# A change to a kernel

A Trainium2 kernel in Tile for eight cores. Each change is traced through the code before it is run; then its result is given, and at the end why.

## The inputs

From the reference program:

~~~python
D_MODEL = 1024
BATCH = 1
SEQ = 1024
DEPTH = 1
N_MEM = 256
ATTN_HEADS = 8
ATTN_KV_HEADS = 2
ATTN_HEAD_DIM = 64
ATTN_WIDTH = ATTN_HEADS * ATTN_HEAD_DIM
ATTN_KV_WIDTH = ATTN_KV_HEADS * ATTN_HEAD_DIM
WINDOW = 128
BLOCK = 128
RET_HEADS = 4
RET_HEAD_DIM = 128
RET_WIDTH = RET_HEADS * RET_HEAD_DIM
RET_CHUNK = 128
MIX_WIDTH = ATTN_WIDTH + RET_WIDTH
IN_COLS = ATTN_WIDTH + 2 * ATTN_KV_WIDTH + 4 * RET_WIDTH
XA_HEADS = 4
XA_HEAD_DIM = D_MODEL // XA_HEADS
D_FF = -(-(8 * D_MODEL) // (3 * 256)) * 256
ROPE_THETA = 10000.0
EPS = 1e-6
kernel_name = "hybrid_swa_retention_memxattn_block"
_drawn_inputs = setup_float32
def setup_float32(seed: int = 0) -> dict:
    key = jax.random.key(0)
    ks = jax.random.split(key, 24)
    f32 = jnp.float32
    def w(k, shape, fan_in):
        return jax.random.normal(k, shape, f32) * (fan_in ** -0.5)
    def gain(k, n):
        return 1.0 + 0.05 * jax.random.normal(k, (DEPTH, n), f32)
    base = 1.0 - jnp.exp2(-5.0 - jnp.arange(RET_HEADS, dtype=f32))
    base_logit = jnp.log(base / (1.0 - base))
    return {
        "x": jax.random.normal(ks[0], (BATCH, SEQ, D_MODEL), f32),
        "mem": jax.random.normal(ks[1], (BATCH, N_MEM, D_MODEL), f32),
        "norm_mix_pre": gain(ks[2], D_MODEL),
        "norm_mix_post": gain(ks[3], D_MODEL),
        "w_in": w(ks[4], (DEPTH, D_MODEL, IN_COLS), D_MODEL),
        "attn_sink": 0.5 * jax.random.normal(ks[5], (DEPTH, ATTN_HEADS), f32),
        "attn_out_norm": gain(ks[6], ATTN_WIDTH),
        "ret_decay_fwd": base_logit[None] + 0.1 * jax.random.normal(ks[7], (DEPTH, RET_HEADS), f32),
        "ret_decay_bwd": base_logit[None] + 0.1 * jax.random.normal(ks[8], (DEPTH, RET_HEADS), f32),
        "ret_gn": gain(ks[9], RET_WIDTH),
        "w_out": w(ks[10], (DEPTH, MIX_WIDTH, D_MODEL), MIX_WIDTH),
        "norm_xa_pre": gain(ks[11], D_MODEL),
        "norm_xa_post": gain(ks[12], D_MODEL),
        "norm_mem": gain(ks[13], D_MODEL),
        "xa_wq": w(ks[14], (DEPTH, D_MODEL, D_MODEL), D_MODEL),
        "xa_wkv": w(ks[15], (DEPTH, D_MODEL, 2 * D_MODEL), D_MODEL),
        "xa_wo": w(ks[16], (DEPTH, D_MODEL, D_MODEL), D_MODEL),
        "norm_ffn_pre": gain(ks[17], D_MODEL),
        "norm_ffn_post": gain(ks[18], D_MODEL),
        "ffn_w_gu": w(ks[19], (DEPTH, D_MODEL, 2 * D_FF), D_MODEL),
        "ffn_w_down": w(ks[20], (DEPTH, D_FF, D_MODEL), D_FF),
    }
def setup_float32(seed=0):
    import zlib
    import numpy as np
    out = dict(_drawn_inputs(seed))
    spreads = {}
    factors = {'attn_sink': 8.0, 'ret_gn': 2.868}
    for name, (base, spread) in spreads.items():
        noise = np.random.default_rng([zlib.crc32(name.encode()), seed]).standard_normal(out[name].shape)
        drawn = base * np.exp(spread * noise) if base else spread * noise
        out[name] = __import__('jax').numpy.asarray(drawn.astype(out[name].dtype))
    for name, factor in factors.items():
        out[name] = (out[name] * factor).astype(out[name].dtype)
    return out
def setup_inputs():
    return {k: jnp.asarray(v).astype(jnp.bfloat16) for k, v in setup_float32(0).items()}
~~~

## The kernel

This version passes the check below. Parts that the changes do not touch are left out, as marked.

~~~python
import numpy as np
import ml_dtypes
import concourse.bass as bass
from concourse import mybir
from concourse.libnrt import (
    PhysicalAddress,
    get_dma_mask_from_physical,
    logical_to_physical_core_id,
)
BF = mybir.dt.bfloat16
F32 = mybir.dt.float32
ACT = mybir.ActivationFunctionType
OP = mybir.AluOpType
AX = mybir.AxisListType
POOL = mybir.EngineType.Pool
GROUP = [list(range(8))]
NEG = -30000.0
EPS = 1e-6
WINDOW = 3
def input_shard_spec():
    return {
        "x": (None, "core_a", None),
        "ffn_w_down": (None, "hbm", None),
    }
def half_table():
# ... lines 26 to 29 left out
    for half in range(2):
        pos = np.arange(half * 512, half * 512 + 512, dtype=np.float32)
        for n, d in enumerate((64, 128)):
# ... lines 33 to 35 left out
            out[half, :, n * 1024 : n * 1024 + 512] = np.tile(np.cos(ang), (reps, 1))
            out[half, :, n * 1024 + 512 : n * 1024 + 1024] = np.tile(np.sin(ang), (reps, 1))
# ... lines 38 to 63 left out
def core_of(arm, rank):
    base = arm.logical - arm.logical % 8
    phys = logical_to_physical_core_id((base + rank) % 128, int(arm) // 128, trn_type="TRN2")
    pa = PhysicalAddress.from_phys(phys)
    assert pa.rid == arm.pa.rid
    return pa, get_dma_mask_from_physical(arm.pa.phys % 128, phys)
def split_mask(mask, parts, k):
    engines = [e for e in range(16) if mask >> e & 1]
    n = len(engines) // parts
    return sum(1 << e for e in engines[k * n : (k + 1) * n])
def point_to_point(tc, cc, plan):
    for arm in tc.SwitchCoreId([POOL], n=256):
        rank = arm.logical % 8
        transfers = []
        for peer, share, shares, pieces in plan(rank):
            pa, mask = core_of(arm, peer)
            transfers.append(
                bass.RemoteDMATransfer(
                    dma_engine_mask=split_mask(mask, shares, share),
                    pieces=[
                        ([src], [bass.Dst(dst, rid=pa.rid, pnc=pa.pnc, write_sem=cc.sems[0].sem)])
                        for src, dst in pieces
                    ],
                )
            )
        cc.remote_dma_fused(transfers)
def kernel(tc, ins, outs):
    nc = tc.nc
    out = outs[0]
    V, S, G, T, SP = nc.vector, nc.scalar, nc.gpsimd, nc.tensor, nc.sync
    d_half = nc.inline_tensor(half_table().astype(ml_dtypes.bfloat16), name="half_tab")
    d_cb = nc.inline_tensor(const_table().astype(ml_dtypes.bfloat16), name="const_b")
    NC = const_table().shape[1]
# ... lines 97 to 107 left out
    ):
        def wt(name, shape, dt=BF, tag=None):
            return W.tile(shape, dt, name=name, tag=tag or name)
        after = mybir.DependencyInfo(mybir.DependencyClass.Sync, mybir.DependencyReason.DATA)
        bulk = []
        def load(dst, src):
            inst = SP.dma_start(out=dst, in_=src)
            if len(bulk) >= WINDOW:
                tc.add_manual_dep(inst.ins, bulk[-WINDOW].ins.name, after, reason="bulk window")
            bulk.append(inst)
        vr = wt("vr", [8, 128])
        S.dma_start(out=vr[:], in_=ins["norm_mix_pre"][0, :].rearrange("(k p) -> k p", p=128))
# ... lines 120 to 124 left out
        S.dma_start(out=cb[:], in_=d_cb[:, :])
        ident, rotA, rotR, mL, mR = (cb[:, n * 128 : (n + 1) * 128] for n in range(5))
        w_in = ins["w_in"][0].rearrange("(k p) c -> p k c", p=128)
        w1 = wt("w1", [128, 8, 832], tag="wo")
        htab = wt("htab", [128, 2308], tag="x2")
        def part(n, dst):
            SP.dma_start(out=w1[:, :, dst : dst + 128], in_=w_in[:, :, bass.ds(i4 * 128 + (768 + 512 * n), 128)])
        SP.dma_start(out=w1[:, :, 0:128], in_=w_in[:, :, bass.ds(i4 * 128, 128)])
# ... lines 133 to 154 left out
        load(wkv[:, :, 128:256], w_kv[:, :, bass.ds(pid * 128 + 1024, 128)])
        def big(name, src, k, cols, tag=None):
            t = wt("w_" + name, [128, k, cols], tag=tag)
            view = src.rearrange("(k p) c -> p k c", p=128)
            for a in range(k):
                load(t[:, a, :], view[:, a, :])
            return t
        w_out = big("out", ins["w_out"][0], 8, 1024, tag="wout")
        x_own = wt("x_own", [128, 1024])
        load(x_own[:], ins["x"][0, bass.ds(i4 * 128, 128), :])
        nwb = {}
        def rowvec(name):
            nwb[name] = wt("b_" + name, [128, 1024])
            load(nwb[name][:], ins[name][0:1, :].broadcast_to([128, 1024]))
        rowvec("norm_mix_post")
        wgu = wt("wgu", [128, 8, 2, 1408])
        gu = ins["ffn_w_gu"][0].rearrange("(k p) c -> p k c", p=128)
        def load_gu(lo, n):
            for part_ in range(2):
                for k in range(0, 8, 2):
                    load(
                        wgu[:, k : k + 2, part_, lo : lo + n],
                        gu[:, k : k + 2, bass.ds(par * 1408 + (2816 * part_ + lo), n)],
                    )
        wq_b = big("q1", ins["xa_wq"][0, 512:1024, :], 4, 1024, tag="wqb")
        load_gu(0, 384)
        S.preload_act_table_set("natural_log_exp_and_others")
        zero = wt("zero", [128, 512])
        V.memset(zero[:], 0.0)
        def warm(n):
            ps = PA.tile([128, 512], F32, name="warm", tag="a")
            for _ in range(n):
                T.matmul(ps[:], zero[:, 0:128], zero[:], start=True, stop=True)
        qz = wt("qz", [128, 2, 512])
        neg_half = wt("neg_half", [128, 4], F32)
# ... lines 190 to 198 left out
        ext = wt("ext", [128, 128])
        dist = wt("dist", [128, 896], F32, tag="tmp")
        G.iota(dist[:], [[1, 896]], base=-384, channel_multiplier=-1, allow_small_or_imprecise_dtypes=True)
        posq = wt("posq", [128, 512], F32, tag="xp")
        G.iota(posq[:], [[1, 512]], base=0, channel_multiplier=0, allow_small_or_imprecise_dtypes=True)
        posk = wt("posk", [128, 4], F32)
        G.iota(posk[:], [[128, 4]], base=0, channel_multiplier=1, allow_small_or_imprecise_dtypes=True)
        warm(15)
        def pow_rstd(mean_sq, name):
            r2 = wt(name + "p", [128, 1], F32)
            G.tensor_tensor(r2[:], mean_sq, neg_half[:, 0:1], OP.pow)
            return r2
        def row_square(src, name, on_act=True):
            junk = WK.tile([128, 1024], BF, name="junk")
            ssq = wt("q_" + name, [128, 1], F32)
            if on_act:
                S.activation(junk[:], src[:], ACT.Square, scale=1.0 / 32, accum_out=ssq[:])
            else:
                V.scalar_tensor_tensor(junk[:], src[:], 1.0 / 1024, src[:], OP.mult, OP.mult, accum_out=ssq[:])
            return ssq
        def row_rstd(ssq, name):
            V.tensor_scalar(ssq[:], ssq[:], EPS, None, OP.add)
            return pow_rstd(ssq[:], "r_" + name)
        def row_scale(src, r, name, tag):
            o = wt("n_" + name, [128, 1024], tag=tag)
            V.tensor_scalar(o[:], src[:], r[:], None, OP.mult)
            return o
        vps = PA.tile([128, 8], BF, name="vps", tag="a")
        T.transpose(vps[:], vr[0:8, :], ident[0:8, 0:8])
        vc1 = wt("vc1", [128, 8], F32)
        xT = wt("xT", [128, 8, 512], tag="wqa")
        q0 = row_square(x_sb[0], "x0")
        r0 = row_rstd(q0, "x0")
        q1 = row_square(x_sb[1], "x1", False)
        r1_ = row_rstd(q1, "x1")
        q2 = row_square(x_sb[2], "x2")
        q3 = row_square(x_sb[3], "x3")
        xn = [None] * 4
        xn[0] = row_scale(x_sb[0], r0, "x0", "e4")
        r2_ = row_rstd(q2, "x2")
        xn[1] = row_scale(x_sb[1], r1_, "x1", "e5")
        V.tensor_copy(vc1[:], vps[:])
        nc_mix = vc1[:, 0:8]
        r3_ = row_rstd(q3, "x3")
        xn[2] = row_scale(x_sb[2], r2_, "x2", "e6")
        pss = []
        for b in range(4):
            if b == 3:
                xn[3] = row_scale(x_sb[3], r3_, "x3", "e7")
            if b % 2 == 0:
                pss.append([PA.tile([128, 4, 256], BF, name="xps", tag="a") for _ in range(2)])
            for k in range(8):
                T.transpose(pss[b // 2][k // 4][:, k % 4, b % 2 * 128 : b % 2 * 128 + 128], xn[b][:, k * 128 : (k + 1) * 128], ident)
            if b % 2 == 1:
                for kk in range(4):
                    for kq in range(2):
                        k = kq * 4 + kk
                        dst = xT[:, k, b // 2 * 256 : b // 2 * 256 + 256]
                        if kq == 0:
                            V.tensor_scalar(dst, pss[b // 2][kq][:, kk, :], nc_mix[:, k : k + 1], None, OP.mult)
                        else:
                            S.activation(dst, pss[b // 2][kq][:, kk, :], ACT.Copy, scale=nc_mix[:, k : k + 1])
                        if b == 1 and kk == 1 and kq == 0:
                            V.tensor_copy(w1[:, :, 192:256], w1[:, :, 128:192])
        ab = wt("ab", [128, 2], F32)
        V.tensor_scalar(ab[:], dec[:], -1.0, None, OP.mult)
        V.tensor_tensor(ab[:], ab[:], dec[:], OP.min)
        S.activation(ab[:], ab[:], ACT.Exp)
        S.activation(ab[:], ab[:], ACT.Ln, bias=1.0)
        lg = wt("lg", [128, 2], F32)
        V.tensor_scalar(lg[:], dec[:], 0.0, None, OP.min)
        hf = wt("hf", [128, 4], F32)
        V.tensor_copy(hf[:], htab[:, 2304:2308])
# ... lines 272 to 275 left out
        for t, first, second in ((own, hf[:, 1:2], hf[:, 0:1]), (far, hf[:, 0:1], hf[:, 1:2])):
            V.tensor_tensor(t[:, 0:1], lgf, first, OP.mult)
            V.scalar_tensor_tensor(t[:, 0:1], lgb, second, t[:, 0:1], OP.mult, OP.add)
            V.tensor_scalar(t[:, 1:3], hf[:, 2:4], t[:, 0:1], None, OP.mult)
        V.tensor_tensor(own[:, 3:4], own[:, 1:2], own[:, 0:1], OP.subtract)
        nlb = wt("nlb", [128, 1], F32)
        V.tensor_scalar(nlb[:], lgb, -1.0, None, OP.mult)
        everything = slice(0, 128)
        def proj(c0, parts=1):
            ps = PA.tile([128, 512], F32, name="z", tag="a")
            w = 512 // parts
            for p_ in range(parts):
                for k in range(8):
                    T.matmul(ps[:, p_ * w : p_ * w + w], w1[:, k, c0 : c0 + 128], xT[:, k, p_ * w : p_ * w + w], start=(k == 0), stop=(k == 7))
            return ps
        def rope_copy(ps, scale, tab, eng):
            z = WK.tile([128, 512], BF, name="zsb")
            S.activation(z[:], ps[:], ACT.Copy, scale=scale)
            t1 = WK.tile([128, 512], BF, name="rt1")
            eng.tensor_tensor(t1[:], z[:], htab[:, tab : tab + 512], OP.mult)
            return z, t1
        def rope_rot(z, rot):
            rp = PA.tile([128, 512], F32, name="zr", tag="a")
            T.matmul(rp[:], rot, z[:], start=True, stop=True)
            return rp
        def rope_add(t1, rp, tab, outs_):
            t2 = WK.tile([128, 512], BF, name="rt2")
            V.tensor_tensor(t2[:], rp[:], htab[:, tab + 512 : tab + 1024], OP.mult)
            for rows, o in outs_:
                V.tensor_tensor(o, t1[rows, :], t2[rows, :], OP.add)
        rv = wt("rv", [128, 4, 128])
        v_own = wt("v_own", [128, 4, 64])
        def v_pair(b2):
            vp = PA.tile([128, 2, 192], F32, name="vp", tag="a")
            for bb in range(2):
                b = b2 * 2 + bb
                for k in range(8):
                    T.matmul(vp[:, bb, :], xT[:, k, b * 128 : (b + 1) * 128], w1[:, k, 640:832], start=(k == 0), stop=(k == 7))
            return vp
        def v_copy(b2, vp):
            S.activation(v_own[:, b2 * 2 : b2 * 2 + 2, :], vp[:, :, 0:64], ACT.Copy)
            S.activation(rv[:, b2 * 2 : b2 * 2 + 2, :], vp[:, :, 64:192], ACT.Copy)
        arow = wt("arow", [128, 4, 128])
        def keys(blk):
            return kL[:] if blk < 0 else kR[:] if blk > 3 else kT[:, blk * 128 : (blk + 1) * 128]
        def values(blk):
            return vL[:] if blk < 0 else vR[:] if blk > 3 else v_own[:, blk, :]
        def scores(b, top=True):
            rowL = htab[:, 2048:2176] if b == 0 else mL
            rowR = hRs if b == 3 else mRs
            nm = PP.tile([128, 2], F32, name="nm")
            srs = []
            for h in range(2):
                sr = PB.tile([128, 512], F32, name="sr", tag="b")
                q = qz[:, h, b * 128 : (b + 1) * 128]
                T.matmul(sr[:, 0:128], q, keys(b - 1), start=True, stop=False)
                T.matmul(sr[:, 0:128], ident, rowL, start=False, stop=True)
                T.matmul(sr[:, 128:256], q, keys(b), start=True, stop=True)
                T.matmul(sr[:, 256:385], ident, rowR[:, h, :], start=True, stop=False)
                T.matmul(sr[:, 256:384], q, keys(b + 1), start=False, stop=True)
                if top:
                    minus_max(sr, nm, h)
                srs.append(sr)
            p = PP.tile([128, 2, 385], BF, name="p")
            den = PP.tile([128, 2], F32, name="den")
            return srs, nm, p, den
        def minus_max(sr, nm, h):
            V.tensor_reduce(nm[:, h : h + 1], sr[:, 0:385], AX.X, OP.max, negate=True)
        def exps(srs, nm, p, den, heads=(0, 1)):
            for h in heads:
                S.activation(p[:, h, :], srs[h][:, 0:385], ACT.Exp, bias=nm[:, h : h + 1], accum_out=den[:, h : h + 1])
            return p, den
        def turn(p, den, on_act):
            pp = PA.tile([128, 6, 128], BF, name="pp", tag="a")
            for h in range(2):
                for kb_ in range(3):
                    T.transpose(pp[:, h * 3 + kb_, :], p[:, h, kb_ * 128 : (kb_ + 1) * 128], ident)
            pT = WK.tile([128, 6, 128], BF, name="pT")
            V.reciprocal(den[:], den[:])
            if on_act:
                S.activation(pT[:], pp[:], ACT.Copy)
            else:
                V.tensor_copy(pT[:], pp[:])
            return pT
        def weigh(b, pT, den):
            op = PA.tile([128, 2, 64], F32, name="op", tag="a")
            for h in range(2):
                for kb_ in range(3):
                    T.matmul(op[:, h, :], pT[:, h * 3 + kb_, :], values(b + kb_ - 1), start=(kb_ == 0), stop=(kb_ == 2))
            V.tensor_tensor(
                arow[:, b, :].rearrange("p (h d) -> p h d", h=2), op[:], den[:].unsqueeze(2).broadcast_to([128, 2, 64]), OP.mult
            )
# ... lines 368 to 385 left out
            def plan(rank):
                if rank < 4:
                    return [(rank + 4, 0, 1, [(kT[:, 384:512], kL[:]), (v_own[:, 3, :], vL[:])])]
                return [(rank - 4, 0, 1, [(kT[:, 0:128], kR[:]), (v_own[:, 0, :], vR[:])])]
            point_to_point(tc, cc, plan)
            cc.wait_inc(cc.sems[0], 8, acquire=[kL[:], kR[:], vL[:], vR[:]], expected_ns=6000)
        kd = wt("kd", [128, 4], F32)
        S.activation(kd[:], posk[:], ACT.Exp, bias=own[:, 3:4], scale=own[:, 2:3])
        tq = wt("tq", [128, 512])
        S.activation(tq[:], posq[:], ACT.Exp, bias=far[:, 1:2], scale=far[:, 2:3])
        dm = wt("dm", [128, 896], F32, tag="kva")
        V.tensor_scalar(dm[:], dist[:], nlb[:], None, OP.mult)
        V.scalar_tensor_tensor(dm[:], dist[:], lgf, dm[:], OP.mult, OP.min)
        rk_z = proj(384)
        vps2 = PA.tile([128, 29], BF, name="vps2", tag="a")
        T.transpose(vps2[:], vr2[:], ident[0:29, 0:29])
        vc = wt("vc", [128, 29], F32)
        V.tensor_copy(vc[:], vps2[:])
        nc_xa, nc_mem, nc_ffn = (vc[:, 8 * n : 8 * n + 8] for n in range(3))
        nc_attn = vc[:, 24:28]
        gn_c = vc[:, 28:29]
# ... lines 407 to 413 left out
        def mem_square(b):
            junk = WK.tile([128, 1024], BF, name="junk")
            S.activation(junk[:], mem_sb[b][:], ACT.Square, scale=1.0 / 32, accum_out=qm[:, b : b + 1])
        def act_rstd(dst, mean_sq):
            S.activation(dst, mean_sq, ACT.Ln, bias=epsc[:])
            S.activation(dst, dst, ACT.Exp, scale=-0.5)
        mem_square(0)
        rm = wt("rm", [128, 2], F32)
# ... lines 422 to 424 left out
        rkp = PA.tile([128, 4, 128], BF, name="rkp", tag="a")
        for n in range(4):
            T.transpose(rkp[:, n, :], rkT[:, n * 128 : (n + 1) * 128], ident)
        zrq, t1rq = rope_copy(rq_z, 1.0, 1024, G)
        s2 = scores(2)
        mn = [wt(f"n_m{b}", [128, 1024], tag=f"e{10 + b}") for b in range(2)]
        kx = wt("kx", [128, 4, 128], tag="e5")
        for n in range(4):
            S.activation(kx[:, n, :], rkp[:, n, :], ACT.Copy, scale=kd[:, n : n + 1])
        pT1 = turn(p1, den1, False)
        rprq = rope_rot(zrq, rotR)
        p2, den2 = exps(*s2)
        rqT = wt("rqT", [128, 512])
        rope_add(t1rq, rprq, 1024, [(everything, rqT[:])])
        g_z = PA.tile([128, 512], F32, name="g_z", tag="a")
        def proj_g(ks):
            for k in ks:
                T.matmul(g_z[:], w1[:, k, 512:640], xT[:, k, :], start=(k == 0), stop=(k == 7))
        stp = PA.tile([128, 128], F32, name="stp", tag="a")
        for n in range(4):
            T.matmul(stp[:], kx[:, n, :], rv[:, n, :], start=(n == 0), stop=(n == 3))
        state = wt("state", [128, 128])
        S.activation(state[:], stp[:], ACT.Copy)
        mem_square(1)
        with tc.collective(replica_groups=GROUP, shared_outs=[ext[:]], sems=1, stream="state") as cc:
            point_to_point(tc, cc, lambda rank: [(rank ^ 4, 0, 1, [(state[:], ext[:])])])
            cc.wait_inc(cc.sems[0], 8, acquire=[ext[:]], expected_ns=6000)
        qx = wt("qx", [128, 512], tag="e4")
        G.tensor_tensor(qx[:], rqT[:], tq[:], OP.mult)
        sd = [wt(f"sd{m}", [128, 512], tag=f"e{m}") for m in range(4)]
        def decay_scores(m):
            pool, tag = ((PA, "a"), (PB, "b"))[m % 2]
            sp = pool.tile([128, 512], F32, name="sp", tag=tag)
            T.matmul(sp[:], rkT[:, m * 128 : (m + 1) * 128], rqT[:], start=True, stop=True)
            return sp
        def decayed(m, sp):
            V.tensor_tensor(sd[m][:], sp[:], dmask[:, 384 - 128 * m : 896 - 128 * m], OP.mult)
        proj_g(range(0, 2))
        weigh(1, pT1, den1)
        s0 = scores(0, False)
        minus_max(s0[0][0], s0[1], 0)
        sp0 = decay_scores(0)
# ... lines 467 to 469 left out
        proj_g(range(2, 4))
        pT2 = turn(p2, den2, True)
        minus_max(s0[0][1], s0[1], 1)
        sp2 = decay_scores(2)
# ... lines 474 to 478 left out
        decayed(2, sp2)
        decayed(3, sp3)
        gt = wt("gt", [128, 512], F32)
        S.activation(gt[:], g_z[:], ACT.Exp, scale=-1.0)
        s3 = scores(3)
        S.activation(gt[:], gt[:], ACT.Ln, bias=1.0)
        pT0 = turn(p0, den0, False)
        yps = []
        for n2 in range(2):
            yps.append(PA.tile([128, 2, 128], F32, name="yp", tag="a"))
            for n in (2 * n2, 2 * n2 + 1):
                c = slice(n * 128, (n + 1) * 128)
                for m in range(4):
                    T.matmul(yps[n2][:, n % 2, :], sd[m][:, c], rv[:, m, :], start=(m == 0), stop=False)
                T.matmul(yps[n2][:, n % 2, :], qx[:, c], ext[:], start=False, stop=True)
        yp = lambda n: yps[n // 2][:, n % 2, :]
        p3, den3 = exps(*s3)
        S.activation(gt[:], gt[:], ACT.Exp, scale=-1.0)
        for b in range(2):
            V.tensor_scalar(mn[b][:], mem_sb[b][:], rm[:, b : b + 1], None, OP.mult)
        weigh(2, pT2, den2)
        st6 = wt("st6", [128, 4, 6], F32)
        mv = wt("mv", [128, 4, 2], F32)
        for n in range(4):
            V.bn_stats(st6[:, n, :], yp(n))
        for n in range(4):
            V.bn_aggr(mv[:, n, :], st6[:, n, :])
        rs = wt("rs", [128, 4], F32)
        mpss = [PB.tile([128, 4, 256], BF, name="mps", tag="b") for _ in range(2)]
        def mem_turn(b):
            for k in range(8):
                T.transpose(mpss[k // 4][:, k % 4, 128 * b : 128 * b + 128], mn[b][:, k * 128 : (k + 1) * 128], ident)
        pT3 = turn(p3, den3, True)
        weigh(0, pT0, den0)
        act_rstd(rs[:], mv[:, :, 1])
        sg = wt("sg", [128, 512], tag="e7")
        V.tensor_tensor(sg[:], gt[:], g_z[:], OP.mult)
        mem_turn(0)
        weigh(3, pT3, den3)
        mem_turn(1)
        nmr = wt("nmr", [128, 2], F32)
        V.scalar_tensor_tensor(nmr[:], mv[:, 2:4, 0], -1.0, rs[:, 2:4], OP.mult, OP.mult)
        yn = wt("yn", [128, 4, 128])
        for n in range(2):
            V.tensor_scalar(yn[:, n, :], yp(n), mv[:, n, 0:1], rs[:, n : n + 1], OP.subtract, OP.mult)
        for n in range(2, 4):
            S.activation(yn[:, n, :], yp(n), ACT.Identity, bias=nmr[:, n - 2 : n - 1], scale=rs[:, n : n + 1])
        ynp = PA.tile([128, 4, 128], BF, name="ynp", tag="a")
        for n in (0, 2, 1, 3):
            T.transpose(ynp[:, n, :], yn[:, n, :], ident)
        rT = wt("rT", [128, 4, 128], tag="e6")
        V.scalar_tensor_tensor(
            rT[:], ynp[:], gn_c, sg[:].rearrange("p (n c) -> p n c", n=4), OP.mult, OP.mult
        )
        def within_half(src, dst, stream):
            with tc.collective(replica_groups=GROUP, shared_outs=[dst[:]], sems=1, stream=stream) as cc:
                def plan(rank):
                    base = rank - rank % 4
                    return [(base + (rank + s) % 4, s, 4, [(src[:, (rank + s) % 4, :], dst[:, rank % 4, :])]) for s in range(4)]
                point_to_point(tc, cc, plan)
                cc.wait_inc(cc.sems[0], 16, acquire=[dst[:]], expected_ns=5000)
        arcv = wt("arcv", [128, 4, 128])
        within_half(arow, arcv, "mix_a")
        rrcv = wt("rrcv", [128, 4, 128])
        within_half(rT, rrcv, "mix_r")
        warm(2)
        memT = wt("memT", [128, 8, 256])
        for k in (4, 5, 6, 7, 0, 1, 2, 3):
            if k < 4:
                V.tensor_scalar(memT[:, k, :], mpss[0][:, k, :], nc_mem[:, k : k + 1], None, OP.mult)
            else:
                S.activation(memT[:, k, :], mpss[1][:, k - 4, :], ACT.Copy, scale=nc_mem[:, k : k + 1])
        kvs = wt("kvs", [128, 512])
        kps = PA.tile([128, 512], F32, name="kps", tag="a")
# ... lines 553 to 559 left out
        junk = WK.tile([128, 1024], BF, name="junk")
        S.activation(junk[:, 0:512], arow_in, ACT.Square, scale=512.0 ** -0.5, accum_out=sa[:])
        act_rstd(sa[:], sa[:])
        an = wt("an", [128, 512])
        V.tensor_scalar(an[:], arow_in, sa[:], None, OP.mult)
        H = (slice(0, 512), slice(512, 1024))
        def rows_part(ps, n, lhs, w, ks, start, stop):
            for idx, k in enumerate(ks):
                T.matmul(ps[:], lhs(k), w(k)[:, H[n]], start=start and idx == 0, stop=stop and idx == len(ks) - 1)
        Q = tuple(slice(n * 256, (n + 1) * 256) for n in range(4))
        def bank_pair(name):
            return [PB.tile([128, 512], F32, name=name, tag="b") for _ in range(2)]
        def bank_quad(name):
            return [PB.tile([128, 256], F32, name=name, tag="b") for _ in range(4)]
        def quarter_part(ps, n, lhs, w, ks, start, stop):
            for idx, k in enumerate(ks):
                T.matmul(ps[n][:], lhs(k), w(k)[:, Q[n]], start=start and idx == 0, stop=stop and idx == len(ks) - 1)
        w_out_k = lambda k: w_out[:, k, :]
        mix = bank_quad("mix")
        for n in range(2):
            quarter_part(mix, n, lambda k: rrcv[:, k - 4, :], w_out_k, range(4, 8), True, False)
        aps = PA.tile([128, 4, 128], BF, name="aps", tag="a")
        for k in range(4):
            T.transpose(aps[:, k, :], an[:, k * 128 : (k + 1) * 128], ident)
        aT = wt("aT", [128, 4, 128])
        for k in range(4):
            V.tensor_scalar(aT[:, k, :], aps[:, k, :], nc_attn[:, k : k + 1], None, OP.mult)
        for n in range(2, 4):
            quarter_part(mix, n, lambda k: rrcv[:, k - 4, :], w_out_k, range(4, 8), True, False)
        for n in range(4):
            quarter_part(mix, n, lambda k: aT[:, k, :], w_out_k, range(4), False, True)
        S.activation(kvs[:], kps[:], ACT.Copy)
        kva = wt("kva", [128, 8, 512])
        with tc.collective(replica_groups=GROUP, shared_outs=[kva[:]], sems=1, stream="kv") as cc:
            inc = cc.remote_dma_broadcast_einops(kva[:], kvs[:], remote_sem=cc.sems[0], repeat="R p f -> S p R f")
            cc.wait_inc(cc.sems[0], inc, acquire=[kva[:]], expected_ns=8000)
        wq_h = [big("q0", ins["xa_wq"][0, 0:512, :], 4, 1024, tag="wqa"), wq_b]
        wq = lambda k: wq_h[k // 4][:, k % 4, :]
        wo = big("o", ins["xa_wo"][0], 8, 1024, tag="wo")
        rowvec("norm_xa_post")
        rowvec("norm_ffn_post")
        load_gu(384, 512)
        load_gu(896, 512)
        wd = []
        for k in range(11):
            t = wt(f"wd{k}", [128, 1024], tag=f"e{k}")
            load(t[:], ins["ffn_w_down"][0, k * 128 : (k + 1) * 128, :])
            wd.append(t)
        def quarter_stats(f, w_name, t, name):
            jk = WK.tile([128, 1024], BF, name="junk")
            ssq = wt("q_" + name, [128, 4], F32)
            s0 = wt("s_" + name, [128, 1], F32)
            for n in range(4):
                S.activation(jk[:, Q[n]], f[n][:], ACT.Square, scale=1.0 / 32, accum_out=ssq[:, n : n + 1])
                if n == 3:
                    V.tensor_tensor(s0[:], s0[:], ssq[:, 2:3], OP.add)
                V.tensor_tensor(t[:, Q[n]], f[n][:], nwb[w_name][:, Q[n]], OP.mult)
                if n == 1:
                    V.scalar_tensor_tensor(s0[:], ssq[:, 0:1], EPS, ssq[:, 1:2], OP.add, OP.add)
            return rstd_of(ssq[:, 3:4], s0, name)
        def rstd_of(rest, s0, name):
            r_ = wt("r_" + name, [128, 1], F32)
            S.activation(r_[:], rest, ACT.Ln, bias=s0[:])
            S.activation(r_[:], r_[:], ACT.Exp, scale=-0.5)
            return r_
        def row_sums(src, name):
            jk = WK.tile([128, 1024], BF, name="junk")
            ssq = wt("q_" + name, [128, 2], F32)
            for n in range(2):
                S.activation(jk[:, H[n]], src[:, H[n]], ACT.Square, scale=1.0 / 32, accum_out=ssq[:, n : n + 1])
            return ssq
        def row_rstd2(ssq, name):
            s0 = wt("s_" + name, [128, 1], F32)
            V.tensor_scalar(s0[:], ssq[:, 0:1], EPS, None, OP.add)
            return rstd_of(ssq[:, 1:2], s0, name)
        def residual(f, x_old, w_name, name):
            t = wt("t_" + name, [128, 1024], F32, tag="tmp")
            ob = wt(name + "b", [128, 1024], tag="m3")
            o = wt(name, [128, 1024], F32)
            r = quarter_stats(f, w_name, t, name)
            for n in range(2):
                V.scalar_tensor_tensor(ob[:, H[n]], t[:, H[n]], r[:], x_old[:, H[n]], OP.mult, OP.add)
            def full():
                for n in range(2):
                    V.scalar_tensor_tensor(o[:, H[n]], t[:, H[n]], r[:], x_old[:, H[n]], OP.mult, OP.add)
                return o
            return ob, full
        def to_cols(src, cols, dst, acts, gap=0):
            for kq in range(2):
                ps = PA.tile([128, 4, 128], BF, name="tps", tag="a")
                for kk in range(4):
                    k = kq * 4 + kk
                    T.transpose(ps[:, kk, :], src[:, k * 128 : (k + 1) * 128], ident)
                if kq == 0 and gap:
                    warm(gap)
                for kk in range(4):
                    k = kq * 4 + kk
                    if kq in acts:
                        S.activation(dst(k), ps[:, kk, :], ACT.Copy, scale=cols[:, k : k + 1])
                    else:
                        V.tensor_scalar(dst(k), ps[:, kk, :], cols[:, k : k + 1], None, OP.mult)
        x1b, x1_full = residual(mix, x_own, "norm_mix_post", "x1")
        warm(5)
        h1T = wt("h1T", [128, 8, 128], tag="m1")
        to_cols(x1b, nc_xa, lambda k: h1T[:, k, :], (0,))
        q_h1 = row_sums(x1b, "h1")
        q2T = wt("q2T", [128, 8, 128], tag="m2")
        r16 = wt("r16", [128, 1], F32)
        xm = wt("xm", [128, 4], F32)
        xp = wt("xp", [128, 4, 256])
        xd = wt("xd", [128, 4], F32)
        xpn = wt("xpn", [128, 4, 256])
        xpT = wt("xpT", [128, 8, 128], tag="m1b")
        xoT = wt("xoT", [128, 8, 128], tag="m2b")
        xs = {}
        qps = {}
        def query(h):
            qps[h] = PA.tile([128, 2, 128], F32, name="qps", tag="a")
            for d in range(2):
                c = 2 * h + d
                for k in range(8):
                    T.matmul(qps[h][:, d, :], wq(k)[:, c * 128 : (c + 1) * 128], h1T[:, k, :], start=(k == 0), stop=(k == 7))
        def query_out(h):
            S.activation(q2T[:, 2 * h : 2 * h + 2, :], qps[h][:], ACT.Copy)
        def mem_scores(h):
            pool, tag = ((PA, "a"), (PB, "b"))[h < 2]
            xs[h] = pool.tile([128, 256], F32, name="xs", tag=tag)
            for d in range(2):
                T.matmul(xs[h][:], q2T[:, 2 * h + d, :], kva[:, 2 * h + d, 0:256], start=(d == 0), stop=(d == 1))
        def mem_top(h):
            c = xm[:, h : h + 1]
            V.tensor_reduce(c, xs[h][:], AX.X, OP.max, negate=True)
            V.tensor_tensor(c, c, r16[:], OP.mult)
        def mem_exp(h):
            S.activation(xp[:, h, :], xs[h][:], ACT.Exp, bias=xm[:, h : h + 1], scale=r16[:], accum_out=xd[:, h : h + 1])
        def mem_norm(h):
            V.reciprocal(xd[:, h : h + 1], xd[:, h : h + 1])
            V.tensor_scalar(xpn[:, h, :], xp[:, h, :], xd[:, h : h + 1], None, OP.mult)
        xpp = {}
        def mem_flip(h):
            xpp[h] = PA.tile([128, 2, 128], BF, name="xpp", tag="a")
            for m in range(2):
                T.transpose(xpp[h][:, m, :], xpn[:, h, m * 128 : (m + 1) * 128], ident)
        def mem_flip_out(h):
            V.tensor_copy(xpT[:, 2 * h : 2 * h + 2, :], xpp[h][:])
        xo = {}
        def mem_weigh(h):
            xo[h] = PA.tile([128, 2, 128], F32, name="xo", tag="a")
            for d in range(2):
                for m in range(2):
                    T.matmul(
                        xo[h][:, d, :], kva[:, 2 * h + d, 256 + 128 * m : 384 + 128 * m], xpT[:, 2 * h + m, :],
                        start=(m == 0), stop=(m == 1),
                    )
        def mem_weigh_out(h):
            S.activation(xoT[:, 2 * h : 2 * h + 2, :], xo[h][:], ACT.Copy)
        def wo_part(h, ns=range(4)):
            for n in ns:
                quarter_part(ops, n, lambda k: xoT[:, k, :], lambda k: wo[:, k, :], (2 * h, 2 * h + 1), h == 0, h == 3)
        query(0)
        query_out(0)
        query(1)
        r1 = row_rstd2(q_h1, "h1")
        V.tensor_scalar(r16[:], r1[:], 1.0 / 16, None, OP.mult)
        query_out(1)
        mem_scores(0)
# ... lines 726 to 741 left out
        mem_norm(1)
        mem_top(3)
        mem_weigh(0)
        mem_weigh_out(0)
        mem_exp(3)
        mem_flip(1)
        mem_flip_out(1)
        mem_norm(2)
        ops = bank_quad("ops")
        wo_part(0, (0, 1))
        mem_weigh(1)
        mem_weigh_out(1)
        mem_flip(2)
        mem_flip_out(2)
        mem_norm(3)
        wo_part(0, (2, 3))
        wo_part(1, (0, 1))
        mem_weigh(2)
        mem_weigh_out(2)
        mem_flip(3)
        mem_flip_out(3)
        x1 = x1_full()
        wo_part(1, (2, 3))
        wo_part(2, (0, 1))
        mem_weigh(3)
        mem_weigh_out(3)
        wo_part(2, (2, 3))
        wo_part(3)
        x2b, x2_full = residual(ops, x1, "norm_xa_post", "x2")
        warm(9)
        h2T = wt("h2T", [128, 2, 8, 128], tag="memT")
        to_cols(x2b, nc_ffn, lambda k: h2T[:, 0, k, :], (0,), 2)
        with tc.collective(replica_groups=GROUP, shared_outs=[h2T[:, 1, :, :]], sems=1, stream="ffn_in") as cc:
            point_to_point(tc, cc, lambda rank: [(rank ^ 1, 0, 1, [(h2T[:, 0, :, :], h2T[:, 1, :, :])])])
            cc.wait_inc(cc.sems[0], 16, acquire=[h2T[:, 1, :, :]], expected_ns=4000)
        r2 = row_rstd2(row_sums(x2b, "h2"), "h2")
        dg = wt("dg", [128, 128], F32, tag="an")
        V.tensor_scalar(dg[:], ident, r2[:], None, OP.mult)
        rB = wt("rB", [128, 2, 128], F32, tag="yn")
        ones = wt("ones", [128, 128], F32, tag="arow")
        G.memset(ones[:], 1.0)
        actT = wt("actT", [128, 11, 2, 128], tag="kva")
        gat = [wt(f"gat{n}", [128, 2, 8, 256], tag=("wout", "wqa")[n]) for n in range(2)]
        def gate_up(gp, t, part_, slots):
            for k in range(8):
                T.matmul(
                    gp[:, part_, slots, :], wgu[:, k, part_, t * 128 : (t + 1) * 128], h2T[:, slots, k, :], start=(k == 0), stop=(k == 7)
                )
        def spread():
            rps = PB.tile([128, 128], F32, name="rps", tag="b")
            T.matmul(rps[:], ones[:], dg[:], start=True, stop=True)
            V.tensor_copy(rB[:, 0, :], rps[:])
            with tc.collective(replica_groups=GROUP, shared_outs=[rB[:, 1, :]], sems=1, stream="ffn_r") as cc:
                point_to_point(tc, cc, lambda rank: [(rank ^ 1, 0, 1, [(rB[:, 0, :], rB[:, 1, :])])])
                cc.wait_inc(cc.sems[0], 16, acquire=[rB[:, 1, :]], expected_ns=4000)
        S.preload_act_table_set("silu_and_others")
        first = [PA.tile([128, 2, 2, 128], F32, name="gp", tag="a") for _ in range(2)]
        for slot in range(2):
            for t in range(2):
                for part_ in range(2):
                    gate_up(first[t], t, part_, slice(slot, slot + 1))
                if slot == 0 and t == 1:
                    spread()
                    x2 = x2_full()
        for t in range(11):
            if t < 2:
                gp = first[t]
            else:
                gp = PA.tile([128, 2, 2, 128], F32, name="gp", tag="a")
                for part_ in range(2):
                    gate_up(gp, t, part_, slice(0, 2))
            sl = WK.tile([128, 2, 128], BF, name="sl")
            gr = WK.tile([128, 2, 128], F32, name="gr", tag="zsb")
            V.tensor_tensor(gr[:], gp[:, 0, :, :], rB[:], OP.mult)
            S.activation(sl[:], gr[:], ACT.Silu)
            ur = WK.tile([128, 2, 128], BF, name="ur", tag="rt1")
            V.tensor_tensor(ur[:], gp[:, 1, :, :], rB[:], OP.mult)
            V.tensor_tensor(actT[:, t, :, :], sl[:], ur[:], OP.mult)
            if 2 <= t < 10:
                V.memset(gat[(t - 2) // 4][:, (t - 2) % 4 // 2, (t - 2) % 2 * 4 : (t - 2) % 2 * 4 + 4, :], 0.0)
        f1 = bank_pair("f1")
        fs = wt("fs", [128, 1024], tag="m3")
        for n in range(2):
            rows_part(f1[n], n, lambda k: actT[:, k, 1, :], lambda k: wd[k], range(11), True, True)
            if n == 0:
                V.tensor_copy(fs[:, H[n]], f1[n][:])
            else:
                S.activation(fs[:, H[n]], f1[n][:], ACT.Copy)
        fr = wt("fr", [128, 1024], tag="xpn")
        with tc.collective(replica_groups=GROUP, shared_outs=[fr[:]], sems=1, stream="ffn_out") as cc:
            point_to_point(tc, cc, lambda rank: [(rank ^ 1, 0, 1, [(fs[:], fr[:])])])
            cc.wait_inc(cc.sems[0], 16, acquire=[fr[:]], expected_ns=4000)
        S.preload_act_table_set("natural_log_exp_and_others")
        f0 = bank_quad("f0")
        ty = wt("ty", [128, 1024], F32, tag="tmp")
        for n in range(4):
            quarter_part(f0, n, lambda k: actT[:, k, 0, :], lambda k: wd[k], range(11), True, False)
            T.matmul(f0[n][:], ident, fr[:, Q[n]], start=False, stop=True)
        ry = quarter_stats(f0, "norm_ffn_post", ty, "y")
        y = wt("y", [128, 1024], tag="xp")
        for n in range(4):
            c = slice(n * 256, (n + 1) * 256)
            V.scalar_tensor_tensor(y[:, c], ty[:, c], ry[:], x2[:, c], OP.mult, OP.add)
            piece = gat[n // 2][:, n % 2]
            with tc.collective(replica_groups=GROUP, shared_outs=[piece], sems=1, stream=f"out{n}") as cc:
                for arm in tc.SwitchCoreId([POOL], n=256):
                    rank = arm.logical % 8
                    pa, mask = core_of(arm, 0)
                    cc.remote_dma_fused([
                        bass.RemoteDMATransfer(
                            dma_engine_mask=mask, srcs=[y[:, c]],
                            dsts=[bass.Dst(piece[:, rank, :], rid=pa.rid, pnc=pa.pnc, write_sem=cc.sems[0].sem)],
                        )
                    ])
                    if rank == 0:
                        cc.wait_inc(cc.sems[0], 4 * 16 + 4 * 8, acquire=[piece])
        for n in range(4):
            (SP, S)[n % 2].dma_start(
                out=out[0, :, n * 256 : (n + 1) * 256].rearrange("(r p) c -> p r c", p=128),
# ... lines 861 to 863 left out
~~~

## The check

Each version is built for the chip and then run in the instruction-level simulator with its race detector on. The run must end, and the outputs must be finite and agree with the reference within bounds. A version can fail by a data race, a semaphore race, a deadlock, NaN or inf, wrong values, a read of memory that it has not written, or a refusal by the build. The simulator fills memory that was never written with NaN and refuses most reads of bytes that still belong to an earlier tile. Tile gives a tile its slot at its first write; tiles of one tag take their slots in the order in which the code first writes them, while other ready work may be reordered; a deadlock over slots is found when the kernel is built.

## Change 1, to the kernel above

~~~diff
--- before.py
+++ after.py
@@ -497,6 +497,8 @@
         for b in range(2):
             V.tensor_scalar(mn[b][:], mem_sb[b][:], rm[:, b : b + 1], None, OP.mult)
         weigh(2, pT2, den2)
+        sg = wt("sg", [128, 512], tag="e7")
+        V.tensor_tensor(sg[:], gt[:], g_z[:], OP.mult)
         st6 = wt("st6", [128, 4, 6], F32)
         mv = wt("mv", [128, 4, 2], F32)
         for n in range(4):
@@ -511,11 +513,7 @@
         pT3 = turn(p3, den3, True)
         weigh(0, pT0, den0)
         act_rstd(rs[:], mv[:, :, 1])
-        sg = wt("sg", [128, 512], tag="e7")
-        V.tensor_tensor(sg[:], gt[:], g_z[:], OP.mult)
         mem_turn(0)
-        weigh(3, pT3, den3)
-        mem_turn(1)
         nmr = wt("nmr", [128, 2], F32)
         V.scalar_tensor_tensor(nmr[:], mv[:, 2:4, 0], -1.0, rs[:, 2:4], OP.mult, OP.mult)
         yn = wt("yn", [128, 4, 128])
@@ -523,6 +521,8 @@
             V.tensor_scalar(yn[:, n, :], yp(n), mv[:, n, 0:1], rs[:, n : n + 1], OP.subtract, OP.mult)
         for n in range(2, 4):
             S.activation(yn[:, n, :], yp(n), ACT.Identity, bias=nmr[:, n - 2 : n - 1], scale=rs[:, n : n + 1])
+        weigh(3, pT3, den3)
+        mem_turn(1)
         ynp = PA.tile([128, 4, 128], BF, name="ynp", tag="a")
         for n in (0, 2, 1, 3):
             T.transpose(ynp[:, n, :], yn[:, n, :], ident)
@@ -632,37 +632,38 @@
             s0 = wt("s_" + name, [128, 1], F32)
             V.tensor_scalar(s0[:], ssq[:, 0:1], EPS, None, OP.add)
             return rstd_of(ssq[:, 1:2], s0, name)
-        def residual(f, x_old, w_name, name):
-            t = wt("t_" + name, [128, 1024], F32, tag="tmp")
-            ob = wt(name + "b", [128, 1024], tag="m3")
-            o = wt(name, [128, 1024], F32)
+        def residual(f, x_old, x_old_b, w_name, cols, dst, name):
+            warm(5)
+            hps = [PA.tile([128, 2, 128], F32, name="hps", tag="a") for _ in range(4)]
+            for j in range(4):
+                T.matmul(hps[j][:].rearrange("p a b -> p (a b)"), zero[:, 0:128], zero[:, 0:256], start=True, stop=False)
+            for k in range(8):
+                T.matmul(hps[k // 2][:, k % 2, :], x_old_b[:, k * 128 : (k + 1) * 128], ident, start=False, stop=False)
+            t = wt("t_" + name, [128, 1024], tag="tmp")
             r = quarter_stats(f, w_name, t, name)
-            for n in range(2):
-                V.scalar_tensor_tensor(ob[:, H[n]], t[:, H[n]], r[:], x_old[:, H[n]], OP.mult, OP.add)
-            def full():
+            dg = wt("dg_" + name, [128, 128], tag="dg")
+            V.tensor_scalar(dg[:], ident, r[:], None, OP.mult)
+            for k in range(8):
+                T.matmul(hps[k // 2][:, k % 2, :], t[:, k * 128 : (k + 1) * 128], dg[:], start=False, stop=k % 2 == 1)
+            for j in range(4):
+                for k in (2 * j, 2 * j + 1):
+                    if j % 2 == 0:
+                        S.activation(dst(k), hps[j][:, k % 2, :], ACT.Copy, scale=cols[:, k : k + 1])
+                    else:
+                        V.tensor_scalar(dst(k), hps[j][:, k % 2, :], cols[:, k : k + 1], None, OP.mult)
+            def rows():
+                o = wt(name, [128, 1024], F32)
                 for n in range(2):
                     V.scalar_tensor_tensor(o[:, H[n]], t[:, H[n]], r[:], x_old[:, H[n]], OP.mult, OP.add)
                 return o
-            return ob, full
-        def to_cols(src, cols, dst, acts, gap=0):
-            for kq in range(2):
-                ps = PA.tile([128, 4, 128], BF, name="tps", tag="a")
-                for kk in range(4):
-                    k = kq * 4 + kk
-                    T.transpose(ps[:, kk, :], src[:, k * 128 : (k + 1) * 128], ident)
-                if kq == 0 and gap:
-                    warm(gap)
-                for kk in range(4):
-                    k = kq * 4 + kk
-                    if kq in acts:
-                        S.activation(dst(k), ps[:, kk, :], ACT.Copy, scale=cols[:, k : k + 1])
-                    else:
-                        V.tensor_scalar(dst(k), ps[:, kk, :], cols[:, k : k + 1], None, OP.mult)
-        x1b, x1_full = residual(mix, x_own, "norm_mix_post", "x1")
-        warm(5)
+            return rows
         h1T = wt("h1T", [128, 8, 128], tag="m1")
-        to_cols(x1b, nc_xa, lambda k: h1T[:, k, :], (0,))
-        q_h1 = row_sums(x1b, "h1")
+        x1_rows = residual(mix, x_own, x_own, "norm_mix_post", nc_xa, lambda k: h1T[:, k, :], "x1")
+        x1 = x1_rows()
+        x1b = wt("x1b", [128, 1024], tag="m3")
+        for n in range(2):
+            G.tensor_copy(x1b[:, H[n]], x1[:, H[n]])
+        q_h1 = row_sums(x1, "h1")
         q2T = wt("q2T", [128, 8, 128], tag="m2")
         r16 = wt("r16", [128, 1], F32)
         xm = wt("xm", [128, 4], F32)
@@ -760,21 +761,19 @@
         mem_weigh_out(2)
         mem_flip(3)
         mem_flip_out(3)
-        x1 = x1_full()
         wo_part(1, (2, 3))
         wo_part(2, (0, 1))
         mem_weigh(3)
         mem_weigh_out(3)
         wo_part(2, (2, 3))
         wo_part(3)
-        x2b, x2_full = residual(ops, x1, "norm_xa_post", "x2")
-        warm(9)
         h2T = wt("h2T", [128, 2, 8, 128], tag="memT")
-        to_cols(x2b, nc_ffn, lambda k: h2T[:, 0, k, :], (0,), 2)
+        x2_rows = residual(ops, x1, x1b, "norm_xa_post", nc_ffn, lambda k: h2T[:, 0, k, :], "x2")
         with tc.collective(replica_groups=GROUP, shared_outs=[h2T[:, 1, :, :]], sems=1, stream="ffn_in") as cc:
             point_to_point(tc, cc, lambda rank: [(rank ^ 1, 0, 1, [(h2T[:, 0, :, :], h2T[:, 1, :, :])])])
             cc.wait_inc(cc.sems[0], 16, acquire=[h2T[:, 1, :, :]], expected_ns=4000)
-        r2 = row_rstd2(row_sums(x2b, "h2"), "h2")
+        x2 = x2_rows()
+        r2 = row_rstd2(row_sums(x2, "h2"), "h2")
         dg = wt("dg", [128, 128], F32, tag="an")
         V.tensor_scalar(dg[:], ident, r2[:], None, OP.mult)
         rB = wt("rB", [128, 2, 128], F32, tag="yn")
@@ -802,7 +801,6 @@
                     gate_up(first[t], t, part_, slice(slot, slot + 1))
                 if slot == 0 and t == 1:
                     spread()
-                    x2 = x2_full()
         for t in range(11):
             if t < 2:
                 gp = first[t]
@@ -834,9 +832,11 @@
         S.preload_act_table_set("natural_log_exp_and_others")
         f0 = bank_quad("f0")
         ty = wt("ty", [128, 1024], F32, tag="tmp")
-        for n in range(4):
-            quarter_part(f0, n, lambda k: actT[:, k, 0, :], lambda k: wd[k], range(11), True, False)
-            T.matmul(f0[n][:], ident, fr[:, Q[n]], start=False, stop=True)
+        for ns in ((0, 1), (2,), (3,)):
+            for n in ns:
+                quarter_part(f0, n, lambda k: actT[:, k, 0, :], lambda k: wd[k], range(11), True, False)
+            for n in ns:
+                T.matmul(f0[n][:], ident, fr[:, Q[n]], start=False, stop=True)
         ry = quarter_stats(f0, "norm_ffn_post", ty, "y")
         y = wt("y", [128, 1024], tag="xp")
         for n in range(4):
~~~

### Trace

1. Hunks in order.
 - (a) `sg` (tag "e7") and its product of `gt` and `g_z` move up to just after `weigh(2, ...)`.
 - (b) `weigh(3, ...)` and `mem_turn(1)` move down behind the four `yn` writes.
 - (c) `residual` is rewritten: four `hps` tiles (PA, tag "a"), a zero matmul, transposing matmuls, `t` in BF under tag "tmp", a new tag "dg", evacuation to `dst(k)`, and `rows()`. `to_cols` goes. `x1b` (tag "m3") is written by GpSimd.
 - (d) The second call is changed likewise, `x1_full()` is removed, and `x2_rows()` runs after "ffn_in".
 - (e) `x2 = x2_full()` leaves the gate loop.
 - (f) The `f0` loop is regrouped as (0,1), (2,), (3,).

2. Hunk (a): are `gt` and `g_z` final there? `S.activation(gt[:], gt[:], ACT.Exp, scale=-1.0)` stands before `weigh(2, ...)`, and the first `gt` write already reads all of `g_z`. The remaining `proj_g` calls are in left-out lines ahead of that read. Tag "e7" held `xn[3]`, last read by the early transposes, and next holds `wd7`, loaded later in the code. The order xn3, sg, wd7 is unchanged.

3. Hunk (b), slots of tag "a". First the bank counts. `bank_quad` keeps four PB tiles live, each padded to a bank, so PB has at least 4. In the old code `g_z`, two `yp` and the `op` of `weigh(2)` are live together, so PA has at least 4. Eight banks make both 4, if these two pools hold the main share; the pool lines are left out, but `nm`, `p` and `den` of PP are SBUF-style tiles. After the change the first writes in "a" run g_z, yp, yp, op2, pp3, op0, op3, ynp, which is the old order. `g_z` is now freed sooner, so pressure falls.

4. Hunk (b), data. `yn` needs `rs`, `nmr` and `mv`, all written above it, and nothing of `weigh(3)`. `arow[:, 3]` is written before `within_half(arow, ...)`. `mem_turn(1)` fills columns 128:256 of both `mpss` tiles before the `memT` loop reads them. No wait is lost, because every one of these is a tile dependency.

5. Hunk (c), slots. Can four `hps` tiles get banks? At the first call, the last earlier "a" tiles are `kps` (last read by the `kvs` copy), `aps` (read by the `aT` scalings) and two `warm` tiles, which have no reader. All those readers precede in the code and need no later "a" slot. So hps 0..3 take all four banks. Inside `residual`, between `hps` and its evacuation, does anything claim "a"? `quarter_stats` uses WK and W only, and `dg` is SBUF. The next claim is `query(0)`'s `qps`, after evacuation. At the second call the last users are `xpp` and `xo`, each copied out above, while `ops` lives in PB. Again the four fit, and the next claim is `first`. No slot cycle.

6. Accumulation bits. For j=0: the zero matmul with `start=True` writes 256 columns of the bank. It clears the bits of the whole 2 KiB bank and sets those 256, as the Trainium skill's PSUM page describes for `first_mm`. Then k=0 adds into columns 0:128 and k=1 into 128:256, both `start=False`. After the statistics, k=0 and k=1 add again with `dg`. For j=3, k=6 and 7 do the same. There is one start per bank, so no second start wipes a partial sum. `warm` holds a different slot while live, and a bank it used earlier is restarted by the zero matmul.

7. Is a read of the even half refused as an open group? k=0 ends with `stop=False`, k=1 with `stop=True`. The Trainium skill says the last flag has no observable effect on hardware. In the passing code column 384 of `sr` is written by a `stop=False` matmul only (256:385), the closing one covers 256:384, and the column is read. Judged by element, that read would already be open; judged by bank, k odd closes the group here after both halves. Neither reading makes a fault.

8. Operand shapes. `x_old_b[:, k*128:...]` is [128,128] BF stationary and `ident` is BF moving, so the output is the block transposed, [128,128] fp32. `t` block against `dg`: out[c, r] = t[r, c]·r_[r], the wanted transposed term. `t` and `dg` are both BF. The zero matmul gives 256 columns, matching the flattened `hps[j]`. `zero` is memset once and never rewritten in the printed lines. `wt` defaults to BF, so `x_own` is BF too, loaded by `load`. All legal for TensorE.

9. Bank conflicts in evacuation: j=0 and 2 go to ScalarE, j=1 and 3 to VectorE, so each bank has one reader. All matmuls come earlier in the code, and same-bank pairs of two engines are serialised by the bank tracking. k=0's read therefore waits for k=1's last matmul.

10. Tags in SBUF. "tmp": dist (3584 B), t_x1, t_x2 (2048 B), ty (4096 B); `rows()` of x1 reads t_x1 long before t_x2's first write, and `x2_rows()` precedes `ty`. "dg" is new, 256 B per partition: dg_x1, then dg_x2. The later F32 `dg` has tag "an", so it is separate. "m3": x1b, read by the second call's transposes, then `fs`. "x2" held `htab`, finished with in the attention part. "x1" is merely written earlier. Growth is 256 B; the total cannot be formed from the printed lines.

11. `x1b` by `G.tensor_copy` from F32 SBUF to BF SBUF touches no PSUM, so GpSimd may run it. Could the Pool queue be blocked for ever by the "kv" wait in front of it? That wait depends on every core's `kvs` send, written before any `residual`, so no core needs another's `x1b` for it. Both halves are written before the second call reads them.

12. Names removed: `to_cols`, `x1_full`, `x2_full`, `x2b`, `q_h1` source. Printed uses are all replaced: `q_h1` from `x1`, `r2` from `x2`, and the final sum reads `x2`. Lines 726 to 741 are left out and sit amid the memory attention steps; they are not guessed at.

13. "ffn_in": both engines' writes of `h2T[:, 0]` precede the send, its shape is unchanged at 2048 B per partition, and the wait of 16 with its acquire stays. `x2_rows()` and `row_sums` feed `dg` and then `spread()`, still after them. Moving x2 out of the loop removes no wait.

14. Values. `h1T` gets x + bf16(t)·bf16(r) times the gain, with fp32 sums; the statistics come from fp32 x1. Before, the sum itself was rounded to BF. Each new rounding is about 2^-9 relative, on a branch term only, and `x1` and `x2` stay fp32 apart from `t`. The same order of error as before, in a BF kernel. `accum_out` tiles remain F32.

15. Hunk (f): for n=0,1 eleven matmuls each (start at k=0), then `ident` with `fr` closes each; then 2, then 3. Four separate PB banks, so interleaving two open groups clears nothing of the other.

16. Weighing: no fault was met. The riskiest new access is the accumulation into `hps` across a long gap with all four "a" banks held; the zero matmul with `start=True` per bank, and the lack of any "a" claim before evacuation, close it. What remains is the unseen pool sizes, free SBUF and the numerical bound. The forecast is a pass.

Verdict before the run: it passes the check (chance of passing: 86 in 100).

### Result

The version passed the check.

## Why change 1 passed

A near version deadlocked:

~~~text
concourse.bass_interp.DeadlockException: Deadlock detected!
Tile warm_1985 (needed by I-1986, InstMatmult from kernel.py::187) is waiting for a slot of tag 'a' of pool 'pa' (bufs=4); all of that tag's slots are held by hps_1954, hps_1955, hps_1956, hps_1957.
If the tiles on a line above must be live at the same time, raise bufs= for their tag or give some of them another tag.
Core 0, ins I-1987, InstMatmult from kernel.py::187 deadlocked waiting for instruction I-1986, InstMatmult from kernel.py::187 to start in instruction I-1987
Core 0, ins I-1988, InstMatmult from kernel.py::187 deadlocked waiting for instruction I-1987, InstMatmult from kernel.py::187 to start in instruction I-1988
[cut]
~~~

From that version to this one:

~~~diff
--- before.py
+++ after.py
@@ -634,14 +634,16 @@
             return rstd_of(ssq[:, 1:2], s0, name)
         def residual(f, x_old, x_old_b, w_name, cols, dst, name):
+            warm(5)
             hps = [PA.tile([128, 2, 128], F32, name="hps", tag="a") for _ in range(4)]
+            for j in range(4):
+                T.matmul(hps[j][:].rearrange("p a b -> p (a b)"), zero[:, 0:128], zero[:, 0:256], start=True, stop=False)
             for k in range(8):
-                T.matmul(hps[k // 2][:, k % 2, :], x_old_b[:, k * 128 : (k + 1) * 128], ident, start=True, stop=True)
+                T.matmul(hps[k // 2][:, k % 2, :], x_old_b[:, k * 128 : (k + 1) * 128], ident, start=False, stop=False)
             t = wt("t_" + name, [128, 1024], tag="tmp")
             r = quarter_stats(f, w_name, t, name)
             dg = wt("dg_" + name, [128, 128], tag="dg")
             V.tensor_scalar(dg[:], ident, r[:], None, OP.mult)
-            warm(7)
             for k in range(8):
-                T.matmul(hps[k // 2][:, k % 2, :], t[:, k * 128 : (k + 1) * 128], dg[:], start=False, stop=True)
+                T.matmul(hps[k // 2][:, k % 2, :], t[:, k * 128 : (k + 1) * 128], dg[:], start=False, stop=k % 2 == 1)
             for j in range(4):
                 for k in (2 * j, 2 * j + 1):
~~~

The easiest place to break is `residual`, where four `hps` tiles of tag "a" stay live from their first matmul to their evacuation. The near version's message gives pool `pa` `bufs=4`, so `hps` takes every slot.

In the near version `warm(7)` stood between `V.tensor_scalar(dg[:], ident, r[:], None, OP.mult)` and the `t`/`dg` matmuls. Its tile `warm_1985` waits for a slot held by `hps_1954` to `hps_1957`. Those are freed only after the evacuation, which follows the matmuls queued behind `warm` on TensorE. This version has `warm(5)` before the `hps` list and no new "a" tile until the evacuation. The rule, that a tag's tile waits for a free slot, comes from the message.

The accumulation needs the other changed lines. By the Trainium skill's PSUM page, `first_mm` clears the written bits of the whole bank. The near version's `start=True, stop=True` on odd k would clear the even half's bits, so the later `start=False` matmul would overwrite x there (not run: the deadlock came first). One zero matmul over all 256 columns per bank, then only `start=False`, keeps both halves.

On a chip. No chip run of this version is shown, and a pass in the simulator leaves that open.

The trace in hindsight. The forecast was right. Steps 5 and 6 decided it: all four "a" slots held with no further claim, and one start per bank.

Step 3's "run g_z, yp, yp" skips the `op` of `weigh(1)`, `sp0`, `pp2`, `sp2` and `pp0`; the order from `yp` on is unchanged. Step 5's "the last users are `xpp` and `xo`" omits the tile of the second call's own `warm(5)`, which nothing reads.

Step 11 is right that nothing blocks, but its premise, a "kv" wait in the Pool queue in front of the copy, is false: by default `cc.wait_inc` executes nothing and holds no engine, and later accesses to `kva` wait for the count.

Step 14's "on a branch term only" is false: the second call transposes `x1b`, a BF copy of fp32 `x1`.

Step 3's pool size was inferred; the message prints 4 for `pa`. The pass settles free space and, in the simulator only, the bounds. Step 12 left lines 726 to 741 open.

To carry over. When a change holds all slots of a tag across a long accumulation, check that no filler such as `warm` claims that tag before the evacuation. Where two halves of a bank accumulate later, check that one start covers both.
